# A change to a kernel

A Trainium2 kernel in raw Bass. Each change is traced through the code before it is run; then its result is given, and at the end why.

## The inputs

From the reference program:

~~~python
D_MODEL = 1024
BATCH = 1
SEQ = 1024
DEPTH = 1
MLA_HEADS = 8
QK_NOPE_DIM = 128
QK_ROPE_DIM = 64
V_HEAD_DIM = 128
Q_LORA_RANK = 384
KV_LORA_RANK = 256
MLA_WIDTH = MLA_HEADS * V_HEAD_DIM
QK_HEAD_DIM = QK_NOPE_DIM + QK_ROPE_DIM
ROPE_THETA = 10000.0
ATTN_BLOCK = 128
SSM_HEAD_DIM = 64
SSM_HEADS = 16
SSM_WIDTH = SSM_HEADS * SSM_HEAD_DIM
SSM_GROUPS = 2
SSM_STATE = 128
CONV_WIDTH = 4
CHUNK = 128
CONV_CH = SSM_WIDTH + 2 * SSM_GROUPS * SSM_STATE
MIX_WIDTH = MLA_WIDTH + SSM_WIDTH
IN_SPLITS = (Q_LORA_RANK, KV_LORA_RANK + QK_ROPE_DIM, MLA_WIDTH, CONV_CH, SSM_HEADS, SSM_WIDTH)
IN_WIDTH = sum(IN_SPLITS)
DEEPNORM_ALPHA = (2.0 * DEPTH) ** 0.25
DEEPNORM_BETA = (8.0 * DEPTH) ** -0.25
RMS_EPS = 1e-6
LN_EPS = 1e-5
kernel_name = "hybrid_mla_ssd_parallel_heads_deepnorm_adaln"
_drawn_inputs = setup_inputs
def setup_inputs(seed: int = 0) -> dict:
    key = jax.random.key(seed)
    ks = jax.random.split(key, 20)
    f32 = jnp.float32
    n = lambda k, shape, s: jax.random.normal(k, shape, f32) * s
    L = DEPTH
    dt0 = jnp.exp(jax.random.uniform(ks[12], (L, SSM_HEADS), f32, math.log(1e-3), math.log(1e-1)))
    return {
        "x": jax.random.normal(ks[0], (BATCH, SEQ, D_MODEL), f32),
        "c": jax.random.normal(ks[1], (BATCH, D_MODEL), f32),
        "positions": jnp.broadcast_to(jnp.arange(SEQ, dtype=jnp.int32), (BATCH, SEQ)),
        "w_ada": n(ks[2], (L, D_MODEL, 3 * D_MODEL), 0.5 * D_MODEL ** -0.5),
        "b_ada": n(ks[3], (L, 3 * D_MODEL), 0.02),
        "w_in": n(ks[4], (L, D_MODEL, IN_WIDTH), D_MODEL ** -0.5),
        "q_norm_g": 1.0 + n(ks[5], (L, Q_LORA_RANK), 0.05),
        "w_qb": n(ks[6], (L, Q_LORA_RANK, MLA_HEADS * QK_HEAD_DIM), Q_LORA_RANK ** -0.5),
        "kv_norm_g": 1.0 + n(ks[7], (L, KV_LORA_RANK), 0.05),
        "w_kvb": n(ks[8], (L, KV_LORA_RANK, MLA_HEADS * (QK_NOPE_DIM + V_HEAD_DIM)), KV_LORA_RANK ** -0.5),
        "conv_w": n(ks[9], (L, CONV_WIDTH, CONV_CH), CONV_WIDTH ** -0.5),
        "conv_b": n(ks[10], (L, CONV_CH), 0.02),
        "dt_bias": dt0 + jnp.log(-jnp.expm1(-dt0)),
        "a_log": jnp.log(jax.random.uniform(ks[13], (L, SSM_HEADS), f32, 1.0, 16.0)),
        "d_skip": 1.0 + n(ks[14], (L, SSM_HEADS), 0.1),
        "ssm_norm_g": 1.0 + n(ks[15], (L, SSM_WIDTH), 0.05),
        "w_out": n(ks[16], (L, MIX_WIDTH, D_MODEL), DEEPNORM_BETA * MIX_WIDTH ** -0.5),
        "ln_g": 1.0 + n(ks[17], (L, D_MODEL), 0.05),
        "ln_b": n(ks[18], (L, D_MODEL), 0.02),
    }
def setup_inputs(seed=0):
    import zlib
    import numpy as np
    out = dict(_drawn_inputs(seed))
    spreads = {}
    factors = {'b_ada': 5.685,
     'q_norm_g': 8.0,
     'w_qb': 4.023,
     'kv_norm_g': 8.0,
     'conv_b': 8.0,
     'd_skip': 5.303,
     'ssm_norm_g': 6.446,
     'ln_b': 2.909}
    for name, (base, spread) in spreads.items():
        noise = np.random.default_rng([zlib.crc32(name.encode()), seed]).standard_normal(out[name].shape)
        drawn = base * np.exp(spread * noise) if base else spread * noise
        out[name] = __import__('jax').numpy.asarray(drawn.astype(out[name].dtype))
    for name, factor in factors.items():
        out[name] = (out[name] * factor).astype(out[name].dtype)
    return out
~~~

## The kernel

This version passes the check below. Parts that the changes do not touch are left out, as marked.

~~~python
from contextlib import ExitStack
import numpy as np
import concourse.bass as bass
from concourse import mybir
F32 = mybir.dt.float32
F32R = mybir.dt.float32r
I32 = mybir.dt.int32
ALU = mybir.AluOpType
ACT = mybir.ActivationFunctionType
AX = mybir.AxisListType
P = 128
D = 1024
S = 1024
KT = D // P
HB = 512
NHALF = S // HB
HEADS = 8
ROPE = 64
QW = 192
QLT = 3
KLT = 2
LAT = QLT + KLT
SSM_H = 16
NST = 8
CONVT = 12
TAPS = 4
CHUNKS = S // P
W_KV_ROPE = 640
W_ZATT = 704
W_XBC = 1728
W_DT = 3264
W_ZSSM = 3280
Z_ATT0 = 5
Z_SSM0 = 13
C_CONVW, C_CONVB, C_QG, C_KVG, C_SG, NVEC = 24, 72, 84, 87, 89, 97
ALPHA = 2.0 ** 0.25
RMS_EPS = 1e-6
LN_EPS = 1e-5
SCALE = 192.0 ** -0.5
NEG = -1.0e30
MAGIC = 12582912.0
# ... lines 42 to 44 left out
RT = 4
RING = 4
TURNED = (0, 1, 2, 3, 4, 6, 8, 10)
DT0, AC0 = 64, 96
B0 = 64
R_HI, R_LO, R_SEL, NROPEC = 4, 5, 6, 14
def build_layer(nc, x, c, pos, w_ada, b_ada, w_in, qg, w_qb, kvg, w_kvb, conv_w, conv_b, dt_bias,
                a_log, d_skip, ssmg, w_out, ln_g, ln_b, const_in, out):
    scr = nc.dram_tensor("proj_scratch", [21, P, S], F32).ap()
    scy = nc.dram_tensor("ssm_scratch", [NST, P, S], F32).ap()
    scg = nc.dram_tensor("ssm_gated_scratch", [NST, P, S], F32).ap()
    sco = nc.dram_tensor("attn_scratch", [HEADS, P, S], F32).ap()
    ctx = ExitStack()
    with ctx:
        def at(offset, spec):
            made = []
            for name, shape, dt in spec:
                made.append(nc.alloc_sbuf_tensor_at(name, shape, dt, offset=offset))
                offset += -(-int(np.prod(shape[1:])) * 4 // 32) * 32
            return made, offset
        def sem(name):
            return ctx.enter_context(nc.semaphore(name))
        base = -(-nc.sbuf_base // 64) * 64
        (ident, ones, mask_qk, mask_ls, colv, modc, gate_b, dsk, dsr, dtb, alg, ccol, rcst, selc, small), end_c = at(base, [
            ("ident", [P, P], F32), ("ones", [P, P], F32), ("mask_qk", [P, P], F32), ("mask_ls", [P, P], F32),
            ("colv", [P, NVEC], F32), ("modc", [P, 16], F32), ("gate_b", [P, D], F32), ("dsk", [P, NST], F32), ("dsr", [P, SSM_H], F32),
            ("dtb", [P, 1], F32), ("alg", [P, 1], F32), ("ccol", [P, KT], F32), ("rcst", [P, NROPEC], F32), ("selc", [P, 8], F32R),
            ("small", [P, 32], F32)])
# ... lines 73 to 108 left out
        MX, OW = HB * 4, D * 4
        slot_at = [reg_a + q * 2 * (MX + OW) for q in range(3)] + [reg_b]
        raw_at = [reg_b + 2 * (MX + OW), reg_b + 3 * (MX + OW), reg_a + 40 * 1024, reg_a + 40 * 1024 + MX + OW]
        mxh, mxl, owh, owl = zip(*[at(o, [(f"mxh{q}", [P, HB], F32R), (f"mxl{q}", [P, HB], F32R), (f"owh{q}", [P, D], F32R),
                                          (f"owl{q}", [P, D], F32R)])[0] for q, o in enumerate(slot_at)])
        mxr, owr = zip(*[at(o, [(f"mxr{q}", [P, HB], F32), (f"owr{q}", [P, D], F32)])[0] for q, o in enumerate(raw_at)])
        (rs,), _ = at(ta_at, [("rs", [P, 2, S], F32)])
        (res, lgb, lbb, yn, bns, gm), e = at(reg_b + 28 * 1024, [
            ("res", [P, CHUNKS, D], F32), ("lgb", [P, D], F32), ("lbb", [P, D], F32), ("yn", [P, RT, D], F32),
            ("bns", [P, CHUNKS, 24], F32), ("gm", [P, RT, D], F32)])
        assert e <= ta_at
        bank = [ctx.enter_context(nc.psum_tensor(f"bank{i}", [P, 2, HB], F32)) for i in range(4)]
        def bk(i):
            return bank[i // 2][:, i % 2, :]
        FIRST = (2, 3, 0, 1, 4, 5, 6, 7, 8, 9)
        def unit_at(u, h):
            return FIRST.index(u) if isinstance(h, int) and h == 0 else u
        def unit_bank(u, h):
            if isinstance(h, int) and h == 0:
                return bk(4 + FIRST.index(u) % 4)
            return bk(6) if u in (1, 3) else bk(7)
        HW_PART = (slice(0, 768), slice(768, 1280))
# ... lines 131 to 164 left out
        dvec = sem("dve_chain")
# ... lines 166 to 231 left out
        e_split = sem("e_split")
        o_mm = sem("o_mm")
        bank_done = sem("bank_done")
        left_done = sem("left_done")
        res_ready = sem("res_ready")
        res_in = sem("res_in")
        ln_in = sem("ln_in")
        rs_ready = sem("rs_ready")
        norm_ready = sem("norm_ready")
        root_ln = sem("root_ln")
        stat_ready = sem("stat_ready")
        var_ready = sem("var_ready")
        gain_ready = sem("gain_ready")
        y_final = sem("y_final")
        y_final_pool = sem("y_final_pool")
        done = [sem(f"out_stored{q}") for q in range(RT)]
        block = ctx.enter_context(nc.Block())
        class Chain:
            def __init__(self, eng, s):
                self.eng, self.s, self.n, self.base = eng, s, 0, 0
            def link(self, ins):
                ins.then_inc(self.s, 1)
                self.n += 1
                self.eng.wait_ge(self.s, self.base + self.n)
            def loop(self, i, per):
                self.start, self.per = self.n, per
                self.base, self.n = self.start + per * i, 0
            def end(self, count):
                assert self.n == self.per, (self.n, self.per)
                self.base, self.n = 0, self.start + self.per * count
        RIGHT, LEFT = slice(HB, D), slice(0, HB)
        def dt_columns(w):
            return w[:, 0, :, ROPE:P].rearrange("p k (r h) -> p k r h", h=16)
        def u_low(eng, k):
            eng.wait_ge(uf_ready, k + 1)
            return eng.tensor_tensor(ul[:, k, :], uf[:, k % 2, :], uh[:, k, :].bitcast(F32), ALU.subtract)
        def rope_sum(eng, h):
            eng.wait_ge(qr_swapped, 32 * h + 32)
            eng.tensor_tensor(ta[:], ta[:], tb[:], ALU.add).then_inc(qr_sum, 1)
        def rope_low(eng, b, h):
            qr = hd[b][4]
            eng.wait_ge(qr_hi, h + 1)
            eng.tensor_tensor(qr[64:128, :], ta[64:128, :], qr[64:128, :].bitcast(F32),
                              ALU.subtract).then_inc(qr_ready, 1)
        w3 = w_in[0].rearrange("(k p) n -> p k n", p=P)
        @block.sync
        def _(sp):
            sp.dma_start(ccol[:], c[0].rearrange("(p t) -> p t", t=KT)).then_inc(c_in, 16)
            def vectors():
                for dst, src in (
                    (vrow[0:24], b_ada[0].rearrange("(t p) -> t p", p=P)),
                    (vrow[24:72], conv_w[0].rearrange("k (j p) -> (k j) p", p=P)),
                    (vrow[72:84], conv_b[0].rearrange("(t p) -> t p", p=P)),
                    (vrow[84:87], qg[0].rearrange("(t p) -> t p", p=P)),
                    (vrow[87:89], kvg[0].rearrange("(t p) -> t p", p=P)),
                    (vrow[89:97], ssmg[0].rearrange("(t p) -> t p", p=P)),
                ):
                    sp.dma_start(dst, src).then_inc(vec_in, 16)
            def small_inputs():
                for dst, src in (
                    (gate_b[:], b_ada[0, 2 * D:3 * D].partition_broadcast(P)),
                    (dsr[:], d_skip[0].partition_broadcast(P)),
                    (rcst[:], const_in),
                    *[(dst[o:o + 16], src[0].rearrange("(h a) -> h a", a=1))
                      for dst, src in ((dtb, dt_bias), (alg, a_log)) for o in range(DT0, P, 16)],
                ):
                    sp.dma_start(dst, src).then_inc(small_in, 16)
# ... lines 299 to 314 left out
            def address(v):
                return v if isinstance(v, int) else sp.snap(v)
            def load_tile(p, col, wait):
                src = w3[:, :, bass.ds(address(col), P)]
                if wait is not None:
                    sp.wait_ge(w_split, wait)
                sp.dma_start(wraw[:, p], src).then_inc(w_in_sem[p], 16)
            def store_z(tile, p, i):
                dst = scr[bass.ds(address(i), 1)]
                sp.wait_ge(proj_evac, tile)
                sp.dma_start(dst, ost[:, p, :]).then_inc(z_out[p], 16)
            def store_y(i):
                col = address(i * P)
                sp.wait_ge(y_evac, 4 * i + 4)
                sp.dma_start(scy[:, :, bass.ds(col, P)].rearrange("j p l -> p j l"), xd[:]).then_inc(y_out, 16)
# ... lines 330 to 370 left out
            def latent(t):
                sp.wait_ge(w_split, 33 + t if t < 2 else 34)
                if t >= 2:
                    sp.wait_ge(lat_split, t - 1)
                sp.dma_start(wraw[:, t % 2], scr[t].rearrange("p (k n) -> p k n", n=P)).then_inc(lat_in[t % 2], 16)
# ... lines 376 to 391 left out
            def swap_q(h):
                sp.wait_ge(hp_evac, 2 if isinstance(h, int) and h == 0 else 10 * h + 4)
                sp.dma_start(tb[0:64], ta[64:128]).then_inc(qr_swapped, 16)
                sp.dma_start(tb[64:128], ta[0:64]).then_inc(qr_swapped, 16)
            swap_q(0)
            def mixed_and_weights(n):
                q, half, kt = n % RING, n // 16, n % 16
                if n >= RING:
                    sp.wait_ge(e_split, 2 * (n - RING) + 2)
                sp.dma_start(owr[q][:], w_out[0, kt * P:(kt + 1) * P, :]).then_inc(ow_in[q], 16)
                if kt == HEADS - 1:
                    sp.wait_ge(o_out, 16 * HEADS)
                src = sco[kt] if kt < HEADS else scg[kt - HEADS]
                sp.dma_start(mxr[q][:], src[:, half * HB:(half + 1) * HB]).then_inc(mx_in[q], 16)
# ... lines 406 to 428 left out
            def store_rows(s):
                sp.wait_ge(y_final, s + 1)
                sp.wait_ge(y_final_pool, s + 1)
                sp.dma_start(out[0, s * P:(s + 1) * P, :], yn[:, s % RT, :]).then_inc(done[s % RT], 16)
            head_weights(1, 1)
            head_io(0, True)
# ... lines 435 to 437 left out
            head_io(HEADS - 1, False)
            for n in range(4, 32):
                mixed_and_weights(n)
                if n == 8:
                    sp.wait_ge(pv_ready, 2 * HEADS)
                    sp.dma_start(res[:], x[0].rearrange("(s p) d -> p s d", p=P)).then_inc(res_in, 16)
                    sp.dma_start(lgb[:], ln_g[0].partition_broadcast(P)).then_inc(ln_in, 16)
                    sp.dma_start(lbb[:], ln_b[0].partition_broadcast(P)).then_inc(ln_in, 16)
                if 26 <= n < 30:
                    store_rows(n - 26)
            for s in range(RT, CHUNKS - 1):
                store_rows(s)
            for ready, r in ((y_final_pool, RIGHT), (y_final, LEFT)):
                sp.wait_ge(ready, CHUNKS)
                sp.dma_start(out[0, S - P:S, r], yn[:, RT - 1, r]).then_inc(done[RT - 1], 16)
            for q in range(RT):
                sp.wait_ge(done[q], 48 if q == RT - 1 else 32)
        @block.gpsimd
        def _(pool):
            ch = Chain(pool, poolc)
            ch.link(pool.memset(ident[:], 0.0))
            pool.affine_select(ident[:], ident[:], pattern=[[-1, P]], compare_op=ALU.not_equal, fill=1.0,
                               base=0, channel_multiplier=1).then_inc(consts, 1)
            ch.link(pool.memset(mask_qk[:], 0.0))
            pool.affine_select(mask_qk[:], mask_qk[:], pattern=[[-1, P]], compare_op=ALU.is_ge, fill=NEG,
                               base=0, channel_multiplier=1).then_inc(consts, 1)
# ... lines 464 to 467 left out
            def split_tile(p, tile):
                pool.wait_ge(w_hi, tile + 1)
                pool.tensor_tensor(wl[:, p], wraw[:, p], wh[:, p].bitcast(F32), ALU.subtract).then_inc(w_split, 1)
            pool.wait_ge(w_hi, 1)
            pool.tensor_tensor(wl[:, 0, :, 0:ROPE], wraw[:, 0, :, 0:ROPE], wh[:, 0, :, 0:ROPE].bitcast(F32), ALU.subtract)
            pool.tensor_tensor(dt_columns(wl), wraw[:, 0, :, ROPE:ROPE + 16].unsqueeze(2).to_broadcast([P, KT, 4, 16]),
                               dt_columns(wh).bitcast(F32), ALU.subtract).then_inc(w_split, 1)
            split_tile(1, 1)
            for k in range(KT - 2):
# ... lines 477 to 486 left out
            with pool.Fori(0, CHUNKS) as i:
# ... lines 488 to 492 left out
                split_tile(1, 2 * i + 19)
            def weights_low(h, part):
                r = HW_PART[part]
                pool.wait_ge(hw_hi, 2 * h + part + 1)
                pool.tensor_tensor(hwl[:, r], hwr[:, r], hwh[:, r].bitcast(F32), ALU.subtract).then_inc(hw_split, 1)
            for t in range(LAT):
                if t == 2:
# ... lines 500 to 503 left out
                pool.tensor_tensor(lo, wraw[:, t % 2].rearrange("p k n -> p (k n)"), hi.bitcast(F32),
                                   ALU.subtract).then_inc(lat_split, 1)
            def ssm_tile(h, g):
                pool.wait_ge(y_in, 16 * h + 16)
                pool.wait_ge(zy_in, 16 * h + 16)
                pool.tensor_tensor(rl[:, 1, :], rl[:, 1, :], rl[:, 0, :], ALU.mult).then_inc(yg_ready, 1)
                pool.wait_ge(yg_ready, h + 1)
                ch.link(pool.tensor_tensor(rl[:, 0, :], rl[:, 1, :], rl[:, 1, :], ALU.mult))
                pool.tensor_tensor(sqa[:, g, :], sqa[:, g, :], rl[:, 0, :], ALU.add).then_inc(sqa_ready, 1)
            def rope_query(b, h):
                rope_sum(pool, h)
                rope_low(pool, b, h)
                pool.wait_ge(qr_ready, h + 1)
            def gain_right(s):
                pool.wait_ge(norm_ready, s + 1)
                v = yn[:, s % RT, RIGHT]
                ch.link(pool.tensor_tensor(v, v, lgb[:, RIGHT], ALU.mult))
                pool.tensor_tensor(v, v, lbb[:, RIGHT], ALU.add).then_inc(y_final_pool, 1)
            def beside_head(h, b):
                weights_low(h + 1, 1)
                ssm_tile(h, 0 if not isinstance(h, int) else h // 4)
                rope_query(1 - b, h + 1)
                if not (isinstance(h, int) and h == HEADS - 2):
                    weights_low(h + 2, 0)
# ... lines 528 to 530 left out
            ch.loop(0, 2)
            with pool.Fori(0, 2) as pair:
                ch.base, ch.n = ch.start + 2 * pair, 0
                for b in range(2):
                    beside_head(2 * pair + b, b)
            ch.end(2)
            for h in range(4, 7):
                beside_head(h, h % 2)
            ssm_tile(7, 1)
            pool.wait_ge(ln_in, 32)
            for s in range(CHUNKS - 1):
                gain_right(s)
            pool.wait_ge(gain_ready, 1)
            v = yn[:, RT - 1, RIGHT]
            pool.tensor_tensor(v, v, lbb[:, RIGHT], ALU.add).then_inc(y_final_pool, 1)
        @block.tensor
        def _(pe):
            def three(dst, ah, al, bh, bl, start, stop):
                pe.matmul(dst, ah, bh, start=start, stop=False)
                pe.matmul(dst, ah, bl, start=False, stop=False)
                return pe.matmul(dst, al, bh, start=False, stop=stop)
            pe.wait_ge(consts, 4)
            def modulation(k):
                pe.wait_ge(ada_acc, k + 1)
                for part in range(2):
                    mm = pe.matmul(bk(6)[:, 2 * k + part:2 * k + part + 1], acc[:, k % 2, part * P:(part + 1) * P],
                                   ones[:, 0:1], start=True, stop=True)
                mm.then_inc(mod_mm, 1)
            def x_transposes(k):
                pe.wait_ge(x_in[k], 16)
                if k >= 1:
                    pe.wait_ge(uf_ready, k)
                for s in range(CHUNKS):
                    m = pe.transpose(bk(4 + s // 4)[:, (s % 4) * P:(s % 4 + 1) * P],
                                     xin[:, s, k * P:(k + 1) * P], ident[:])
                m.then_inc(xt_ready, 1)
            def proj_mm(p, n, k, start, stop):
                r = slice(n * HB, (n + 1) * HB)
                return three(bk(2 * p + n), wh[:, p, k, :], wl[:, p, k, :],
                             uh[:, k, r], ul[:, k, r], start, stop)
# ... lines 571 to 589 left out
            def proj_tile(p, tile):
                pe.wait_ge(w_split, tile + 1)
                for n in range(NHALF):
                    pe.wait_ge(proj_evac, 2 * tile + n - 3)
                    for k in range(KT):
                        mm = proj_mm(p, n, k, k == 0, k == KT - 1)
                    mm.then_inc(proj_ready, 1)
# ... lines 597 to 612 left out
            with pe.Fori(4, 9) as j:
                for p in range(2):
                    proj_tile(p, 2 * j + p)
            def proj_part(p, n, part, tile):
                if part == 0:
                    if n == 0:
# ... lines 619 to 628 left out
            def acum_rows(r, c):
                if r == 0:
                    pe.wait_ge(bd_ready, c + 1)
                    pe.wait_ge(xdt_ready, c + 1)
                if r >= 2:
                    pe.wait_ge(arg_ready, 4 * c + r - 1)
                for i in range(2):
                    j = 2 * r + i
                    mm = pe.matmul(bk(4 + r % 2)[:, 2 * i * P:2 * (i + 1) * P], selc[:, j:j + 1].to_broadcast([P, P]),
                                   bd[:].rearrange("p q l -> p (q l)"), start=True, stop=True)
                mm.then_inc(acb_ready, 1)
# ... lines 640 to 657 left out
                def fill(count):
                    for _ in range(count):
                        p, n, part = next(parts)
                        proj_part(p, n, part, 2 * c + 18 + p)
# ... lines 662 to 747 left out
            def turn_probs(i, h):
                pe.wait_ge(p_ready, 8 * h + i + 1)
                for t0 in range(0, i + 1, 4):
                    n = TURNED[i] + t0 // 4
                    if not (isinstance(h, int) and h == 0 and n < 2):
                        pe.wait_ge(pt_split, 12 * h + n - 1)
                    for t in range(t0, min(i + 1, t0 + 4)):
                        mm = pe.transpose(bk(4 + n % 2)[:, (t - t0) * P:(t - t0 + 1) * P],
                                          prob[:, i % 2, t * P:(t + 1) * P], ident[:])
                    mm.then_inc(pt_ready, 1)
# ... lines 758 to 770 left out
            def gated_sum(u):
                if u == 0:
                    pe.wait_ge(sqa_ready, HEADS)
                    pe.wait_ge(hp_evac, 10 * HEADS)
                else:
                    pe.wait_ge(sr_copied, u)
                pe.matmul(bk(7), ones[:], sqa[:, u // 2, (u % 2) * HB:(u % 2 + 1) * HB], start=True,
                          stop=True).then_inc(sr_mm, 1)
            def out_rows(n, s, cols=(0, 1)):
                q, half, kt = n % RING, n // 16, n % 16
                if s == 0:
                    pe.wait_ge(e_split, 2 * n + 2)
                if n == 0:
                    for ready, value in (((exp_done, 63),), ((exp_done, 64),), ((pt_split, 96),),
                                         ((o_ready, 16), (sr_copied, 4)))[s]:
                        pe.wait_ge(ready, value)
                if n == 16:
                    pe.wait_ge(res_ready, s + 1)
                rows = slice(s * P, (s + 1) * P)
                for col in cols:
                    c = slice(col * HB, (col + 1) * HB)
                    mm = three(bk(2 * s + col), mxh[q][:, rows], mxl[q][:, rows], owh[q][:, c], owl[q][:, c],
                               kt == 0, kt == 15)
                if cols == (0,):
                    if kt == 15:
                        mm.then_inc(left_done, 1)
                elif kt == 15:
                    mm.then_inc(bank_done, 1)
                elif s == RT - 1:
                    mm.then_inc(o_mm, 1)
# ... lines 801 to 838 left out
            out_rows(1, 2)
            gated_sum(2)
            out_rows(2, 2)
            gated_sum(3)
            out_rows(0, 3)
            out_rows(1, 3)
            out_rows(3, 2)
            out_rows(2, 3)
            out_rows(3, 3)
            for n in range(RING, 28):
                for s in range(RT):
                    out_rows(n, s)
            for s, cols in ((0, (0, 1)), (1, (0, 1)), (2, (0, 1)), (3, (0,)), (3, (1,))):
                for n in range(28, 32):
                    out_rows(n, s, cols)
        @block.scalar
        def _(act):
            ch = Chain(act, actc)
            act.wait_ge(w_in_sem[0], 32)
            act.activation(wh[:, 0, :, 0:ROPE], wraw[:, 0, :, 0:ROPE], ACT.Copy)
            act.activation(dt_columns(wh), wraw[:, 0, :, ROPE:ROPE + 16].unsqueeze(2).to_broadcast([P, KT, 4, 16]),
                           ACT.Copy).then_inc(w_hi, 1)
            act.wait_ge(w_in_sem[1], 16)
            act.activation(wh[:, 1], wraw[:, 1], ACT.Copy).then_inc(w_hi, 1)
            act.wait_ge(colv_ready, 1)
            for k in range(KT):
                act.wait_ge(mod_mm, k + 1)
                for part in range(2):
# ... lines 867 to 877 left out
            def high(p, arrived, tile):
                act.wait_ge(w_in_sem[p], arrived)
                if not isinstance(tile, int) or tile >= 2:
                    act.wait_ge(proj_ready, 2 * tile - 2)
                act.activation(wh[:, p], wraw[:, p], ACT.Copy).then_inc(w_hi, 1)
            def evac(tile, p, dst):
                for n in range(NHALF):
                    act.wait_ge(proj_ready, 2 * tile + n + 1)
                    act.activation(dst[:, n * HB:(n + 1) * HB], bk(2 * p + n), ACT.Copy).then_inc(proj_evac, 1)
# ... lines 887 to 889 left out
            for n in range(NHALF):
                r = slice(n * HB, (n + 1) * HB)
                act.wait_ge(proj_ready, 4 * 0 + 1 + n)
                act.activation(dtv[DT0:P, r], bk(n)[DT0:P], ACT.Identity,
                               bias=dtb[DT0:P]).then_inc(dt_v, 1)
                act.activation(ost[0:ROPE, 0, r], bk(n)[0:ROPE], ACT.Copy).then_inc(proj_evac, 1)
            evac(1, 1, qk[:, 0, :])
            act.activation(small[DT0:P, 0:1], alg[DT0:P], ACT.Exp)
            act.wait_ge(dt_abs, 1)
            ch.link(act.activation(dtw[DT0:P], dtw[DT0:P], ACT.Exp))
            act.activation(dtw[DT0:P], dtw[DT0:P], ACT.Ln, bias=1.0).then_inc(dt_log, 1)
            for t in range(2, 6):
                evac(t, t % 2, qk[:, t - 1, :])
# ... lines 903 to 913 left out
            def conv_tile(j, p, free, before):
                if free:
                    act.wait_ge(conv_done, j - 1)
                evac(j + 6, p, xr[:, p, 3:3 + S])
                high(p, 16 * (j // 2 + 5) + (16 if p == 0 else 0), j + 8)
                if before is not None:
                    act.wait_ge(conv_done, j)
                    act.activation(cx[:, before, :], cx[:, before, :], ACT.Silu).then_inc(silu_done, 1)
# ... lines 922 to 924 left out
            for g in range(2):
                act.activation(rb[:, g, :], bank[2 + g][:].rearrange("p a b -> p (a b)"), ACT.Sqrt,
                               bias=rcst[:, 3:4], scale=1.0 / (384, 256)[g]).then_inc(root_ready, 1)
            with act.Fori(1, 6) as j2:
                for p in range(2):
# ... lines 930 to 938 left out
            def z_half(i, p, n):
                act.wait_ge(proj_ready, 4 * i + 36 + 2 * p + n + 1)
                if n == 0:
                    act.wait_ge(z_out[p], 16 * i + 16)
                act.activation(ost[:, p, n * HB:(n + 1) * HB], bk(2 * p + n), ACT.Silu).then_inc(proj_evac, 1)
            def exp_rows(r, c):
                act.wait_ge(acb_ready, 4 * c + r + 1)
                act.activation(exa[:, r % 2, :], bk(4 + r % 2), ACT.Exp).then_inc(exa_ready, 1)
            def exp_decay(r, c):
                act.wait_ge(arg_ready, 4 * c + r + 1)
                act.activation(dec[:, r % 2, :], dec[:, r % 2, :], ACT.Exp).then_inc(dec_ready, 1)
# ... lines 950 to 983 left out
            def weights_high(h, part):
                r = HW_PART[part]
                if part == 0:
                    act.wait_ge(hw_in, 64 * h + 64)
                if not isinstance(h, int) or h > 0:
                    act.wait_ge(hp_ready, 10 * h - (6, 2)[part])
                act.activation(hwh[:, r], hwr[:, r], ACT.Copy).then_inc(hw_hi, 1)
            def latent_high(t):
                hi = qlh[:, t, :] if t < QLT else ckh[:, t - QLT, :]
                act.wait_ge(lat_in[t % 2], 16 * (t // 2 + 1))
                act.activation(hi, wraw[:, t % 2].rearrange("p k n -> p (k n)"), ACT.Copy).then_inc(lat_hi, 1)
# ... lines 995 to 1014 left out
            def qr_high(b, h):
                act.wait_ge(qr_sum, h + 1)
                act.activation(hd[b][4][:], ta[:], ACT.Copy).then_inc(qr_hi, 1)
            def probs(i, b, h):
                act.wait_ge(s_max, 8 * h + i + 1)
                if not (isinstance(h, int) and h == 0 and i < 2):
                    act.wait_ge(pt_ready, 12 * h + (-2, 0, 1, 2, 3, 4, 6, 8)[i])
                n = (i + 1) * P
                act.activation(prob[:, i % 2, 0:n], bank[i % 2][:].rearrange("p a b -> p (a b)")[:, 0:n], ACT.Exp,
                               bias=small[:, 8 + i % 2:9 + i % 2], scale=SCALE,
                               accum_out=small[:, 12 + i % 2:13 + i % 2]).then_inc(exp_done, 1)
            def turned_high(i, h):
                for t0 in range(0, i + 1, 4):
                    n = TURNED[i] + t0 // 4
                    w = min(i + 1, t0 + 4) - t0
                    act.wait_ge(pt_ready, 12 * h + n + 1)
                    if n == 4:
                        act.wait_ge(pv_ready, 2 * h + 1)
                    if n == 0 and not (isinstance(h, int) and h == 0):
                        act.wait_ge(pv_ready, 2 * h)
                    act.activation(pth[:, t0:t0 + w, (i % 4) * P:(i % 4 + 1) * P],
                                   bk(4 + n % 2)[:, 0:w * P].rearrange("p (t q) -> p t q", q=P),
                                   ACT.Copy).then_inc(pt_hi, 1)
            def gated_copy(u):
                act.wait_ge(sr_mm, u + 1)
                act.activation(rs[:, u // 2, (u % 2) * HB:(u % 2 + 1) * HB], bk(7), ACT.Identity, bias=rcst[:, 3:4],
                               scale=1.0 / HB).then_inc(sr_copied, 1)
            def out_high(n):
                q = n % RING
                if n == 0:
                    act.wait_ge(hp_ready, 10 * HEADS)
                if n == 3:
                    act.wait_ge(pv_ready, 2 * HEADS - 2)
                if n >= RING:
                    m = n - RING
                    if m % 16 == 15:
                        act.wait_ge(bank_done, RT)
                    else:
                        act.wait_ge(o_mm, m - m // 16 + 1)
                act.wait_ge(ow_in[q], 16 * (n // RING + 1))
                act.activation(owh[q][:], owr[q][:], ACT.Copy).then_inc(e_hi, 1)
                act.wait_ge(mx_in[q], 16 * (n // RING + 1))
                if n % 16 >= HEADS:
                    act.wait_ge(mx_norm, 8 * (n // 16) + n % 16 - 7)
                act.activation(mxh[q][:], mxr[q][:], ACT.Copy).then_inc(e_hi, 1)
            def head(h, b, fill, more=True):
                for i in range(8):
# ... lines 1062 to 1091 left out
                head(2 * hp + 2, 0, True)
            head(5, 1, True)
            head(6, 0, True, False)
            head(7, 1, False)
            for u in range(4):
                gated_copy(u)
            def gated_root():
                act.wait_ge(sr_inverse, 4)
                act.activation(rs[:].rearrange("p g s -> p (g s)"), rs[:].rearrange("p g s -> p (g s)"), ACT.Sqrt
                               ).then_inc(rs_ready, 1)
            def deviation(s):
                act.wait_ge(stat_ready, s + 1)
                act.activation(bns[:, s, 16:17], bns[:, s, 13:14], ACT.Sqrt, bias=small[:, 20:21]).then_inc(root_ln, 1)
            def centred(s):
                act.wait_ge(var_ready, s + 1)
                if s >= RT:
                    act.wait_ge(done[s % RT], 16)
                for r in ((slice(0, D),) if s < CHUNKS - 1 else (RIGHT, LEFT)):
                    act.activation(yn[:, s % RT, r], res[:, s, r], ACT.Identity, bias=bns[:, s, 18:19],
                                   scale=bns[:, s, 17:18]).then_inc(norm_ready, 1)
            for n in range(4, 32):
                out_high(n)
                if n == 7:
                    gated_root()
                if 20 <= n < 24:
                    deviation(n - 20)
                if 21 <= n < 25:
                    centred(n - 21)
            for s in range(RT, CHUNKS):
                deviation(s)
                centred(s)
        @block.vector
        def _(dve):
            ch = Chain(dve, dvec)
            dve.memset(small[:, 20:21], LN_EPS)
            dve.wait_ge(c_in, 16)
            def scaled_sum(dst, w):
                ch.link(dve.tensor_scalar(dst, w(0), ccol[:, 0:1], None, ALU.mult))
                for t in range(1, KT):
                    ins = dve.scalar_tensor_tensor(dst, w(t), ccol[:, t:t + 1], dst, ALU.mult, ALU.add)
                    if t < KT - 1:
                        ch.link(ins)
                return ins
            for k in range(KT):
# ... lines 1136 to 1139 left out
                if k == 0:
                    dve.wait_ge(colv_mm, 1)
                    ch.link(dve.tensor_copy(colv[:], bk(7)[:, 0:NVEC]))
                    dve.tensor_scalar(colv[:, 8:16], colv[:, 8:16], 1.0, None, ALU.add).then_inc(colv_ready, 1)
            for k in (KT - 2, KT - 1):
                u_low(dve, k).then_inc(u_split_last, 1)
            dve.wait_ge(w_hi, 3)
            dve.wait_ge(w_split, 2)
            dve.tensor_tensor(wl[:, 0], wraw[:, 0], wh[:, 0].bitcast(F32), ALU.subtract).then_inc(w_split, 1)
            ch.link(dve.memset(cx[:, 12, :], 0.0))
            dve.wait_ge(small_in, 16 * 11)
# ... lines 1151 to 1159 left out
            for k in range(CHUNKS):
                r = slice(k * P, (k + 1) * P)
                dve.tensor_tensor_scan(cx[AC0:AC0 + 16, 12, r], ones[d16, 0:P], dtv[d16, r], 0.0, ALU.mult, ALU.add)
                dve.tensor_tensor_scan(twice[:, r], ones[AC0:P, 0:P], dtv[AC0:P, r], 0.0, ALU.mult,
                                       ALU.add).then_inc(dt_done, 1)
            dve.wait_ge(dt_done, CHUNKS)
            ch.link(dve.tensor_copy(ach[rows], twice))
# ... lines 1167 to 1187 left out
            dve.wait_ge(kr_swapped, 32)
            dve.tensor_tensor(ropex, ropex, ropes, ALU.add).then_inc(kr_sum, 1)
            dve.wait_ge(krh_ready, 1)
            dve.tensor_tensor(krl[:], ropex, krh[:].bitcast(F32), ALU.subtract).then_inc(kr_ready, 1)
            dve.wait_ge(kr_ready, 1)
            dve.wait_ge(gate_mm, 1)
# ... lines 1194 to 1201 left out
            ch.link(dve.tensor_tensor(sqs, qk[:, 4, :], qk[:, 4, :], ALU.mult))
            dve.tensor_tensor(rb[:, 1, :], rb[:, 1, :], sqs, ALU.add).then_inc(sq_ready, 1)
            for p in range(2):
                ch.link(dve.memset(xr[:, p, 0:3], 0.0))
            def conv(j, p, taps, bias, dst):
                dve.wait_ge(proj_evac, 2 * j + 14)
                ch.link(dve.tensor_scalar(dst, xr[:, p, 3:3 + S], taps(3), bias, ALU.mult, ALU.add))
                for k in (2, 1):
                    ch.link(dve.scalar_tensor_tensor(dst, xr[:, p, k:k + S], taps(k), dst, ALU.mult, ALU.add))
                dve.scalar_tensor_tensor(dst, xr[:, p, 0:S], taps(0), dst, ALU.mult, ALU.add).then_inc(conv_done, 1)
# ... lines 1212 to 1253 left out
            def y_out_round(r, c):
                dve.wait_ge(y_ready, 4 * c + r + 1)
                if r == 0:
                    dve.wait_ge(xd_ready, c + 1)
                v = bk(6 + r % 2)[:, 0:2 * P].rearrange("p (j l) -> p j l", j=2)
                dve.tensor_tensor(xd[:, 2 * r:2 * r + 2, :], v, xd[:, 2 * r:2 * r + 2, :], ALU.add).then_inc(y_evac, 1)
# ... lines 1260 to 1320 left out
            def row_max(i, h):
                dve.wait_ge(s_ready, 8 * h + i + 1)
                v = bank[i % 2][:].rearrange("p a b -> p (a b)")
                ch.link(dve.tensor_tensor(v[:, i * P:(i + 1) * P], v[:, i * P:(i + 1) * P], mask_qk[:], ALU.add))
                ch.link(dve.tensor_reduce(small[:, 4 + i % 2:5 + i % 2], v[:, 0:(i + 1) * P], AX.X, ALU.max))
                if not (isinstance(h, int) and h == 0 and i < 2):
                    dve.wait_ge(exp_done, 8 * h + i - 1)
                dve.tensor_scalar(small[:, 8 + i % 2:9 + i % 2], small[:, 4 + i % 2:5 + i % 2], -SCALE, None,
                                  ALU.mult).then_inc(s_max, 1)
            def normalise(i, h):
                dve.wait_ge(exp_done, 8 * h + i + 1)
                ch.link(dve.reciprocal(small[:, 16 + i % 2:17 + i % 2], small[:, 12 + i % 2:13 + i % 2]))
                n = (i + 1) * P
                dve.tensor_scalar(prob[:, i % 2, 0:n], prob[:, i % 2, 0:n], small[:, 16 + i % 2:17 + i % 2], None,
                                  ALU.mult).then_inc(p_ready, 1)
            def turned_low(i, h):
                for t0 in range(0, i + 1, 4):
                    n = TURNED[i] + t0 // 4
                    w = min(i + 1, t0 + 4) - t0
                    dve.wait_ge(pt_hi, 12 * h + n + 1)
                    q = slice((i % 4) * P, (i % 4 + 1) * P)
                    dve.tensor_tensor(ptl[:, t0:t0 + w, q], bk(4 + n % 2)[:, 0:w * P].rearrange("p (t q) -> p t q", q=P),
                                      pth[:, t0:t0 + w, q].bitcast(F32), ALU.subtract).then_inc(pt_split, 1)
            def gate_out(g, h):
                dve.wait_ge(pv_ready, 2 * h + g + 1)
                if g == 0:
                    dve.wait_ge(z_in, 16 * h + 16)
                    if not isinstance(h, int) or h > 0:
                        dve.wait_ge(o_out, 16 * h)
                r = slice(g * HB, (g + 1) * HB)
                dve.tensor_tensor(ob[:, r], bk(6), zs[:, r], ALU.mult).then_inc(o_ready, 1)
            def gated_inverse(u):
                dve.wait_ge(sr_copied, u + 1)
                v = rs[:, u // 2, (u % 2) * HB:(u % 2 + 1) * HB]
                dve.reciprocal(v, v).then_inc(sr_inverse, 1)
            def out_low(n):
                q, half, kt = n % RING, n // 16, n % 16
                if kt >= HEADS:
                    j = kt - HEADS
                    if n == HEADS:
                        dve.wait_ge(rs_ready, 1)
                    dve.wait_ge(mx_in[q], 16 * (n // RING + 1))
                    dve.scalar_tensor_tensor(mxr[q][:], mxr[q][:], colv[:, C_SG + j:C_SG + j + 1],
                                             rs[:, j // 4, half * HB:(half + 1) * HB], ALU.mult,
                                             ALU.mult).then_inc(mx_norm, 1)
                dve.wait_ge(e_hi, 2 * n + 1)
                dve.tensor_tensor(owl[q][:], owr[q][:], owh[q][:].bitcast(F32), ALU.subtract).then_inc(e_split, 1)
                dve.wait_ge(e_hi, 2 * n + 2)
                dve.tensor_tensor(mxl[q][:], mxr[q][:], mxh[q][:].bitcast(F32), ALU.subtract).then_inc(e_split, 1)
            def head(h, b, fill):
                normalise(0, h)
# ... lines 1372 to 1406 left out
            head(7, 1, False)
            def gated(s, r=slice(0, D)):
                return dve.tensor_tensor(gm[:, s % RT, r], bank[s % RT][:].rearrange("p a b -> p (a b)")[:, r],
                                         gate_b[:, r], ALU.mult)
            def residual(s, r=slice(0, D)):
                return dve.scalar_tensor_tensor(res[:, s, r], res[:, s, r], ALPHA, gm[:, s % RT, r], ALU.mult, ALU.add)
            def half_statistics(s, half):
                ch.link(dve.bn_stats(bns[:, s, 6 * half:6 * half + 6], res[:, s, (LEFT, RIGHT)[half]]))
            def statistics(s):
                dve.bn_aggr(bns[:, s, 12:14], bns[:, s, 0:12]).then_inc(stat_ready, 1)
            def scales(s):
                dve.wait_ge(root_ln, s + 1)
                ch.link(dve.reciprocal(bns[:, s, 17:18], bns[:, s, 16:17]))
                dve.scalar_tensor_tensor(bns[:, s, 18:19], bns[:, s, 12:13], -1.0, bns[:, s, 17:18], ALU.mult,
                                         ALU.mult).then_inc(var_ready, 1)
            def gain(s):
                v = yn[:, s % RT, LEFT]
                if s < CHUNKS - 1:
                    dve.wait_ge(norm_ready, s + 1)
                else:
                    w = yn[:, s % RT, RIGHT]
                    dve.wait_ge(norm_ready, CHUNKS)
                    dve.tensor_tensor(w, w, lgb[:, RIGHT], ALU.mult).then_inc(gain_ready, 1)
                    dve.wait_ge(norm_ready, CHUNKS + 1)
                ch.link(dve.tensor_tensor(v, v, lgb[:, LEFT], ALU.mult))
                dve.tensor_tensor(v, v, lbb[:, LEFT], ALU.add).then_inc(y_final, 1)
            for n in range(4, 32):
                if n < 8:
                    gated_inverse(n - 4)
                out_low(n)
                if n == 18:
                    dve.wait_ge(gate_ready, 1)
                    for s in range(RT):
                        dve.wait_ge(bank_done, s + 1)
                        gated(s).then_inc(res_ready, 1)
                    dve.wait_ge(res_in, 16)
                    dve.wait_ge(res_ready, RT)
                    for s in range(RT):
                        residual(s).then_inc(gated_mixed, 1)
                    dve.wait_ge(gated_mixed, RT)
                    dve.wait_ge(ln_in, 32)
                if 20 <= n < 24:
                    half_statistics(n - 20, 0)
                    half_statistics(n - 20, 1)
                    statistics(n - 20)
                if 21 <= n < 25:
                    scales(n - 21)
                if 22 <= n < 26:
                    gain(n - 22)
            for s in range(RT, CHUNKS):
                if s < CHUNKS - 1:
                    dve.wait_ge(bank_done, s + 1)
                    ch.link(gated(s))
                    ch.link(residual(s))
                    half_statistics(s, 0)
                    half_statistics(s, 1)
                else:
                    dve.wait_ge(left_done, 1)
                    ch.link(gated(s, LEFT))
                    ch.link(residual(s, LEFT))
                    half_statistics(s, 0)
                    dve.wait_ge(bank_done, s + 1)
                    ch.link(gated(s, RIGHT))
                    ch.link(residual(s, RIGHT))
                    half_statistics(s, 1)
                statistics(s)
                if RT < s < CHUNKS - 1:
                    gain(s - 1)
                scales(s)
            gain(CHUNKS - 2)
            gain(CHUNKS - 1)
_INS = ["x", "c", "positions", "w_ada", "b_ada", "w_in", "q_norm_g", "w_qb", "kv_norm_g", "w_kvb", "conv_w", "conv_b",
        "dt_bias", "a_log", "d_skip", "ssm_norm_g", "w_out", "ln_g", "ln_b"]
def constants():
    half = ROPE // 2
    inv = (np.float32(1.0) / np.power(np.float32(10000.0), np.arange(half, dtype=np.float32) / np.float32(half))).astype(np.float32)
    phase = np.repeat([np.pi / 2, np.pi / 2, np.pi, 0.0], half)
    t = np.zeros((P, NROPEC), np.float32)
    t[:, 0], t[:, 1], t[:, 2], t[:, 3] = np.tile(inv, 4), phase, phase / (2 * np.pi), RMS_EPS
    t[0:16, R_HI], t[16:32, R_HI], t[16:32, R_LO] = 1.0, -1.0, 1.0
    for j in range(8):
        for block in range(2):
            head = 2 * j + block
            t[[32 * block + head, 32 * block + 16 + head], R_SEL + j] = 1.0
    return t
def kernel(**inputs):
# ... lines 1493 to 1496 left out
    for name in _INS:
        a = np.ascontiguousarray(inputs[name])
        arrays[f"in_{name}"] = a
        args.append(nc.dram_tensor(f"in_{name}", a.shape, mybir.dt.from_np(a.dtype), kind="ExternalInput").ap())
    arrays["in_constants"] = constants()
    args.append(nc.dram_tensor("in_constants", [P, NROPEC], F32, kind="ExternalInput").ap())
    args.append(nc.dram_tensor("out_0", [1, S, D], F32, kind="ExternalOutput").ap())
# ... lines 1504 to 1507 left out
~~~

## The check

Each version is built for the chip and then run in the instruction-level simulator with its race detector on. The run must end, and the outputs must be finite and agree with the reference within bounds. A version can fail by a data race, a semaphore race, a deadlock, NaN or inf, wrong values, a read of memory that it has not written, or a refusal by the build. The simulator fills memory that was never written with NaN and refuses most reads of bytes that still belong to an earlier tile.

## Change 1, to the kernel above

~~~diff
--- before.py
+++ after.py
@@ -241,7 +241,6 @@
         root_ln = sem("root_ln")
         stat_ready = sem("stat_ready")
         var_ready = sem("var_ready")
-        gain_ready = sem("gain_ready")
         y_final = sem("y_final")
         y_final_pool = sem("y_final_pool")
         done = [sem(f"out_stored{q}") for q in range(RT)]
@@ -260,6 +259,7 @@
                 assert self.n == self.per, (self.n, self.per)
                 self.base, self.n = 0, self.start + self.per * count
         RIGHT, LEFT = slice(HB, D), slice(0, HB)
+        ENDS = (slice(HB, HB + 256), slice(HB + 256, D))
         def dt_columns(w):
             return w[:, 0, :, ROPE:P].rearrange("p k (r h) -> p k r h", h=16)
         def u_low(eng, k):
@@ -447,7 +447,7 @@
                     store_rows(n - 26)
             for s in range(RT, CHUNKS - 1):
                 store_rows(s)
-            for ready, r in ((y_final_pool, RIGHT), (y_final, LEFT)):
+            for ready, r in ((y_final, LEFT), (y_final_pool, RIGHT)):
                 sp.wait_ge(ready, CHUNKS)
                 sp.dma_start(out[0, S - P:S, r], yn[:, RT - 1, r]).then_inc(done[RT - 1], 16)
             for q in range(RT):
@@ -540,9 +540,6 @@
             pool.wait_ge(ln_in, 32)
             for s in range(CHUNKS - 1):
                 gain_right(s)
-            pool.wait_ge(gain_ready, 1)
-            v = yn[:, RT - 1, RIGHT]
-            pool.tensor_tensor(v, v, lbb[:, RIGHT], ALU.add).then_inc(y_final_pool, 1)
         @block.tensor
         def _(pe):
             def three(dst, ah, al, bh, bl, start, stop):
@@ -848,9 +845,16 @@
             for n in range(RING, 28):
                 for s in range(RT):
                     out_rows(n, s)
-            for s, cols in ((0, (0, 1)), (1, (0, 1)), (2, (0, 1)), (3, (0,)), (3, (1,))):
+            for s, cols in ((0, (0, 1)), (1, (0, 1)), (2, (0, 1)), (3, (0,))):
                 for n in range(28, 32):
                     out_rows(n, s, cols)
+            for part, ready in enumerate((left_done, bank_done)):
+                for n in range(28, 32):
+                    q = n % RING
+                    rows = slice(3 * P, 4 * P)
+                    mm = three(bk(7)[:, 256 * part:256 * (part + 1)], mxh[q][:, rows], mxl[q][:, rows],
+                               owh[q][:, ENDS[part]], owl[q][:, ENDS[part]], False, n == 31 and part == 1)
+                mm.then_inc(ready, 1)
         @block.scalar
         def _(act):
             ch = Chain(act, actc)
@@ -1101,14 +1105,14 @@
                                ).then_inc(rs_ready, 1)
             def deviation(s):
                 act.wait_ge(stat_ready, s + 1)
-                act.activation(bns[:, s, 16:17], bns[:, s, 13:14], ACT.Sqrt, bias=small[:, 20:21]).then_inc(root_ln, 1)
+                v = 19 if s == CHUNKS - 1 else 13
+                act.activation(bns[:, s, v + 3:v + 4], bns[:, s, v:v + 1], ACT.Sqrt, bias=small[:, 20:21]).then_inc(root_ln, 1)
             def centred(s):
                 act.wait_ge(var_ready, s + 1)
                 if s >= RT:
                     act.wait_ge(done[s % RT], 16)
-                for r in ((slice(0, D),) if s < CHUNKS - 1 else (RIGHT, LEFT)):
-                    act.activation(yn[:, s % RT, r], res[:, s, r], ACT.Identity, bias=bns[:, s, 18:19],
-                                   scale=bns[:, s, 17:18]).then_inc(norm_ready, 1)
+                act.activation(yn[:, s % RT, :], res[:, s, :], ACT.Identity, bias=bns[:, s, 18:19],
+                               scale=bns[:, s, 17:18]).then_inc(norm_ready, 1)
             for n in range(4, 32):
                 out_high(n)
                 if n == 7:
@@ -1119,7 +1123,8 @@
                     centred(n - 21)
             for s in range(RT, CHUNKS):
                 deviation(s)
-                centred(s)
+                if s < CHUNKS - 1:
+                    centred(s)
         @block.vector
         def _(dve):
             ch = Chain(dve, dvec)
@@ -1421,15 +1426,27 @@
                                          ALU.mult).then_inc(var_ready, 1)
             def gain(s):
                 v = yn[:, s % RT, LEFT]
-                if s < CHUNKS - 1:
-                    dve.wait_ge(norm_ready, s + 1)
-                else:
-                    w = yn[:, s % RT, RIGHT]
-                    dve.wait_ge(norm_ready, CHUNKS)
-                    dve.tensor_tensor(w, w, lgb[:, RIGHT], ALU.mult).then_inc(gain_ready, 1)
-                    dve.wait_ge(norm_ready, CHUNKS + 1)
+                dve.wait_ge(norm_ready, s + 1)
                 ch.link(dve.tensor_tensor(v, v, lgb[:, LEFT], ALU.mult))
                 dve.tensor_tensor(v, v, lbb[:, LEFT], ALU.add).then_inc(y_final, 1)
+            def last_tile(s):
+                for k, (ready, value, r) in enumerate(((left_done, 1, LEFT), (left_done, 2, ENDS[0]), (bank_done, s + 1, ENDS[1]))):
+                    dve.wait_ge(ready, value)
+                    ch.link(gated(s, r))
+                    ch.link(residual(s, r))
+                    ch.link(dve.bn_stats(bns[:, s, 6 * k:6 * k + 6], res[:, s, r]))
+                    if k == 0:
+                        gain(s - 1)
+                dve.bn_aggr(bns[:, s, 18:20], bns[:, s, 0:18]).then_inc(stat_ready, 1)
+                dve.wait_ge(stat_ready, s + 1)
+                dve.wait_ge(done[s % RT], 16)
+                for r, ready in ((LEFT, y_final), (RIGHT, y_final_pool)):
+                    v = yn[:, s % RT, r]
+                    ch.link(dve.scalar_tensor_tensor(v, res[:, s, r], bns[:, s, 18:19], lgb[:, r], ALU.subtract, ALU.mult))
+                    if r == LEFT:
+                        dve.wait_ge(root_ln, s + 1)
+                        ch.link(dve.reciprocal(bns[:, s, 23:24], bns[:, s, 22:23]))
+                    dve.scalar_tensor_tensor(v, v, bns[:, s, 23:24], lbb[:, r], ALU.mult, ALU.add).then_inc(ready, 1)
             for n in range(4, 32):
                 if n < 8:
                     gated_inverse(n - 4)
@@ -1453,28 +1470,17 @@
                     scales(n - 21)
                 if 22 <= n < 26:
                     gain(n - 22)
-            for s in range(RT, CHUNKS):
-                if s < CHUNKS - 1:
-                    dve.wait_ge(bank_done, s + 1)
-                    ch.link(gated(s))
-                    ch.link(residual(s))
-                    half_statistics(s, 0)
-                    half_statistics(s, 1)
-                else:
-                    dve.wait_ge(left_done, 1)
-                    ch.link(gated(s, LEFT))
-                    ch.link(residual(s, LEFT))
-                    half_statistics(s, 0)
-                    dve.wait_ge(bank_done, s + 1)
-                    ch.link(gated(s, RIGHT))
-                    ch.link(residual(s, RIGHT))
-                    half_statistics(s, 1)
+            for s in range(RT, CHUNKS - 1):
+                dve.wait_ge(bank_done, s + 1)
+                ch.link(gated(s))
+                ch.link(residual(s))
+                half_statistics(s, 0)
+                half_statistics(s, 1)
                 statistics(s)
-                if RT < s < CHUNKS - 1:
+                if s > RT:
                     gain(s - 1)
                 scales(s)
-            gain(CHUNKS - 2)
-            gain(CHUNKS - 1)
+            last_tile(CHUNKS - 1)
 _INS = ["x", "c", "positions", "w_ada", "b_ada", "w_in", "q_norm_g", "w_qb", "kv_norm_g", "w_kvb", "conv_w", "conv_b",
         "dt_bias", "a_log", "d_skip", "ssm_norm_g", "w_out", "ln_g", "ln_b"]
 def constants():
~~~

### Trace

1. The hunks, in order.
- `gain_ready` is deleted, along with Pool's closing block that waited on it.
- `ENDS` is added: columns 512:768 and 768:1024.
- SP's two last stores swap order, LEFT on `y_final` first, then RIGHT on `y_final_pool`.
- PE: for s=3, bank 7 is finished as two 256-column parts. `left_done` now reaches 2, and `bank_done` reaches 8 at part 1.
- ACT: `deviation(7)` reads bns column 19 and writes 22. `centred` runs for s=0..6 only, one pass each.
- DVE: `gain` has one form. `last_tile(7)` does statistics, normalisation, gain and bias, and increments `y_final` and `y_final_pool`.

2. Do the PE accumulations still cover each column once? `out_rows(n, 3, (0,))` for n=28..31 writes bk(6) only. Bank 7 was opened with start at n=16 (kt=0) over all 512 columns and continued through n=27. The new loop adds n=28..31 to columns 0:256 and then 256:512 with start False, so the bits are set and each add lands on the partial sum. `ENDS[0]` of `owh` is 512:768, which matches bank 7 columns 0:256. The arithmetic holds. Part 0 never carries stop, and the Trainium skill's PSUM page says `last_mm` has no observable effect on hardware.

3. Do the PE counts hold? `bank_done` gets 4 in the first half, 3 from s=0..2, and 1 from part 1, making 8; DVE waits for `s + 1` = 8. `left_done` gets 1 from bk(6) at n=31 and 1 from part 0, making 2. The `o_mm` increments at n=28..30 vanish with `(3, (1,))`. The largest wait on it is in `out_high(31)`: m=27, value 27-1+1=27. Supply is n=0..14 (15) plus n=16..27 (12), which is 27. No waiter is starved.

4. Is DVE's read of bank 7 separated from PE's writes? After `left_done` ≥ 2, `gated(7, ENDS[0])` reads columns 0:256 of bk(7), all partitions. PE goes straight on to part 1 in columns 256:512 of the same bank, and nothing makes it wait for DVE. The bytes are disjoint, but the Trainium skill's PSUM page says a TensorE write and a VectorE read of one bank and quadrant collide even at disjoint columns. The accesses are therefore unordered. Whether they coincide is less clear: DVE first does bank-6 `gated`, `residual`, `bn_stats` and `gain(6)`, which may outlast the 12 part-1 matmuls. This hazard stays open, dependent on overlap.

5. Statistics layout: `bn_stats` writes bns 0:6, 6:12 and 12:18 for 512, 256 and 256 columns. `bn_aggr` reads 0:18 and writes 18:20. ACT takes the square root of 19 plus LN_EPS into 22, and the reciprocal goes to 23. The row has 24 columns, with no overlap and no unwritten read. The halves are unequal in count. Each six-column record must carry its count for the mean to be right; the Trainium skill does not say. Each `bn_stats` is linked before the aggregate.

6. Does the last tile deadlock? `gain(6)` waits `norm_ready` ≥ 7. That needs `centred(6)`, which needs `var_ready` 7 from `scales(6)`, run before `last_tile`. `centred(6)` also needs `done[2]` ≥ 16, from store 2. ACT then takes `deviation(7)` on `stat_ready` 8, giving `root_ln` 8. `done[3]` ≥ 16 comes from store 3, issued in the n=29 trip of SP. SP's final count on `done[3]` is 16 + 16 + 16 = 48. All of these are reachable.

7. Formula and hazards: `v = (res - mean) * lgb`, linked, then `(v * rstd) + lbb`. This equals the old result. `bns[:, s, 18:19]` is complete because of `dve.wait_ge(stat_ready, s + 1)`. The reciprocal is linked before use. The RIGHT first operation touches other bytes than LEFT's unlinked last one. Slot 3 of `yn` is free after store 3, which waited on both DVE and Pool. All operands are SBUF, and `lgb` and `lbb` arrived before `ln_in` 32.

8. Who increments `y_final_pool` now? Pool does in `gain_right(0..6)`, seven times. DVE does once, in `last_tile`'s RIGHT pass. SP waits at 1..7 in `store_rows` and at 8 at the end. Previously every increment came from Pool, so value 7 meant tile 6's right half was final. Is DVE's increment ordered after Pool's seventh?

9. Following DVE's path to that increment: `bank_done` 8 comes from PE, `norm_ready` 7 from ACT, `root_ln` 8 from ACT, `done[3]` 16 from store 3. Store 3 requires Pool's fourth increment only. ACT's `centred(6)` waits on store 2, which covers less still. None of these waits passes through Pool's fifth, sixth or seventh increment. Pool's `gain_right(6)` starts on the same `norm_ready` 7 and may finish at any time relative to DVE.

10. Thus SP's `sp.wait_ge(y_final_pool, 7)` in `store_rows(6)` can be met by six Pool increments plus DVE's one. `y_final` ≥ 7 from `gain(6)` does not help: it is DVE's own left half. With Pool slow, store 6 would read `yn[:, 2, RIGHT]` while Pool is still multiplying or adding. On the likely timing Pool wins, but no wait enforces it. The value 8 needs all eight increments and is sound by itself. By contrast, the shared `w_split` has DVE wait for value 2 before adding its own.

11. Weighing. Values, counts and progress look right, and no unwritten read appears. Two unordered places remain: the bank-7 split (step 4), which is a conflict of bank without shared bytes, and the mixed increments on `y_final_pool` (step 10), where different increments can meet the wait for 7. The bank conflict would be met earlier if a bank is treated as one resource, but it depends on overlap. The semaphore ambiguity is present in the ordering graph on every schedule. The forecast is a semaphore race on `y_final_pool`, with the bank-7 conflict second.

Verdict before the run: it fails with a semaphore race (chance of passing: 13 in 100).

### Result

The version failed with a data race.

~~~text
PsumBankConflict: PSUM bank conflict (core 0): DVE READ(bank3) and the earlier PE WRITE(bank3) both use PSUM bank 7, partitions 0-31, and nothing orders them: the earlier instruction is PE instruction #4541 and engine DVE is only synchronized with PE instructions through #4529.
Prior Instruction I-4010 :  PE Matmult out=[dt.float32@bank3_set+768:[[1024, 128], [1, 256]]] in=[dt.float32r@owh3_141_set+768:[[1024, 128], [1, 256]], dt.float32r@mxl3_140_set+384:[[512, 128], [1, 128]]] start_tensor_calc=False stop_tensor_calc=True tile_size=(128, 128) tile_position=(0, 0)  update:S[bank_done]++1
Current Instruction I-6863 : DVE TensorTensor wait:S[left_done]>=2 out=[dt.float32@gm_157_set+3584:[[4096, 128], [1, 256]]] in=[dt.float32@bank3_set+512:[[1024, 128], [1, 256]], dt.float32@gate_b_55_set+512:[[1024, 128], [1, 256]]] op=AluOpType.mult  update:S[dve_chain]++1
~~~

## Trying a fix

Step 4 found it: DVE's `left_done` ≥ 2 covers PE through #4529, while part 1 runs twelve matmuls to #4541 in bank 7. Part 1 needs another bank, free after `gated(4)`; a wait would lose the overlap. Step 10's mixed `y_final_pool` needs one incrementing engine.

~~~diff
--- before.py
+++ after.py
@@ -448,6 +448,6 @@
             for s in range(RT, CHUNKS - 1):
                 store_rows(s)
-            for ready, r in ((y_final, LEFT), (y_final_pool, RIGHT)):
-                sp.wait_ge(ready, CHUNKS)
+            for value, r in ((CHUNKS, LEFT), (CHUNKS + 1, RIGHT)):
+                sp.wait_ge(y_final, value)
                 sp.dma_start(out[0, S - P:S, r], yn[:, RT - 1, r]).then_inc(done[RT - 1], 16)
             for q in range(RT):
@@ -850,9 +850,11 @@
                     out_rows(n, s, cols)
             for part, ready in enumerate((left_done, bank_done)):
+                if part == 1:
+                    pe.wait_ge(var_ready, RT + 1)
                 for n in range(28, 32):
                     q = n % RING
                     rows = slice(3 * P, 4 * P)
-                    mm = three(bk(7)[:, 256 * part:256 * (part + 1)], mxh[q][:, rows], mxl[q][:, rows],
-                               owh[q][:, ENDS[part]], owl[q][:, ENDS[part]], False, n == 31 and part == 1)
+                    mm = three(bk(7 - 7 * part)[:, 0:256], mxh[q][:, rows], mxl[q][:, rows],
+                               owh[q][:, ENDS[part]], owl[q][:, ENDS[part]], n == 28 and part == 1, n == 31)
                 mm.then_inc(ready, 1)
         @block.scalar
@@ -1433,6 +1435,11 @@
                 for k, (ready, value, r) in enumerate(((left_done, 1, LEFT), (left_done, 2, ENDS[0]), (bank_done, s + 1, ENDS[1]))):
                     dve.wait_ge(ready, value)
-                    ch.link(gated(s, r))
-                    ch.link(residual(s, r))
+                    if k < 2:
+                        ch.link(gated(s, (LEFT, RIGHT)[k]))
+                        ch.link(residual(s, (LEFT, RIGHT)[k]))
+                    else:
+                        g = gm[:, s % RT, r]
+                        ch.link(dve.tensor_tensor(g, bk(0)[:, 0:256], gate_b[:, r], ALU.mult))
+                        ch.link(dve.tensor_tensor(res[:, s, r], res[:, s, r], g, ALU.add))
                     ch.link(dve.bn_stats(bns[:, s, 6 * k:6 * k + 6], res[:, s, r]))
                     if k == 0:
@@ -1441,5 +1448,5 @@
                 dve.wait_ge(stat_ready, s + 1)
                 dve.wait_ge(done[s % RT], 16)
-                for r, ready in ((LEFT, y_final), (RIGHT, y_final_pool)):
+                for r, ready in ((LEFT, y_final), (RIGHT, y_final)):
                     v = yn[:, s % RT, r]
                     ch.link(dve.scalar_tensor_tensor(v, res[:, s, r], bns[:, s, 18:19], lgb[:, r], ALU.subtract, ALU.mult))
~~~

PE leaves bank 7 before `left_done` reaches 2. Its last quarter starts afresh in bank 0 after `var_ready` 5, which follows `gated(4)`; DVE adds that product to the residual after `bank_done` 8. `y_final` reaches 9 from DVE alone, and Pool alone supplies `y_final_pool` 1 to 7. The new wait depends on no later PE work. The remaining risks are reading the unfinished accumulation and the unequal `bn_stats` records; both look acceptable. Chance of passing: 82 in 100.

The patched version passed the check.

The run confirms that the patched version passes, with values inside the bounds; it was not run on a chip. The patch cures the bank conflict and keeps the overlap. It gives up one bank for the sum: PE waits for `var_ready` 5, and DVE multiplies and adds 256 columns more. The `y_final` hunk, which leaves `y_final_pool` to Pool, was not tested alone. One incrementing engine was not the only remedy for `y_final_pool`: DVE's increment would also be safe after a wait for Pool's seven.

## Why change 1 failed

The deciding rule, in the message and the Trainium skill's PSUM page, is that two engines on one bank and quadrant conflict, whatever the columns, where nothing orders them. In the kernel before the change, `left_done` covered bank 6 alone, and the last tile's bank 7 was read after `bank_done` reached 8.

On a chip, overlap raises `PSUM_COLLISION`, and colliding reads mostly return wrong data.

The trace in hindsight. Step 4 found the exact pair but left it open on whether the reader would be late enough. Step 11 then ranked it second because "it depends on overlap". That was the error: duration is no ordering. After `left_done` ≥ 2, no printed DVE wait covers part 1 before `gated(s, ENDS[0])`, so this hazard too is in the ordering graph on every schedule, and it precedes the `y_final_pool` increment in DVE's own order.

Recounting steps 3 and 6 gives the same 27, 8 and 48.

The second fault, in steps 8 to 10, follows from the code: DVE's increment is ordered neither after `store_rows(6)`'s wait for 7 nor after Pool's seven increments. No run reported it. The patched version does not have it, because DVE takes `y_final` to 9 instead. The unequal `bn_stats` records of step 5 remain there, and the outputs agree within bounds.

To carry over. When two engines access PSUM, as when a result is handed over in column parts, check that the two accesses, reads included, lie in different banks or in different quadrants. If they share both bank and quadrant, look for a semaphore that orders the engines, and never count on one of them being late.
